# A change to a kernel

A Trainium2 kernel in raw Bass. Each change is traced through the code before it is run; then its result is given, and at the end why.

## The inputs

From the reference program:

~~~python
D_MODEL = 1024
BATCH = 1
SEQ = 1024
DEPTH = 2
DEC_BATCH = 8
DEC_SEQ = 16
PAST_LEN = 256
CHUNK = 64
HEAD_DIM = 64
A_HEADS = 6
A_KV_HEADS = 2
A_GROUP = A_HEADS // A_KV_HEADS
WINDOW = 128
WIN_CHUNKS = WINDOW // CHUNK
B_HEADS = 4
B_DIM = HEAD_DIM // 2
B_VDIM = 2 * B_DIM
C_HEADS = 6
MIX_WIDTH = A_HEADS * HEAD_DIM + B_HEADS * B_VDIM + C_HEADS * HEAD_DIM
IN_SIZES = (A_HEADS * HEAD_DIM, A_KV_HEADS * HEAD_DIM, A_KV_HEADS * HEAD_DIM,
            B_HEADS * 2 * B_DIM, B_HEADS * 2 * B_DIM, B_HEADS * B_VDIM,
            C_HEADS * HEAD_DIM, C_HEADS * HEAD_DIM, C_HEADS * HEAD_DIM, C_HEADS)
N_IN = sum(IN_SIZES)
IN_SPLITS = tuple(int(v) for v in np.cumsum(IN_SIZES)[:-1])
D_FF = -(-8 * D_MODEL // (3 * 256)) * 256
N_BUCKETS = 32
MAX_DISTANCE = 1024
QBLOCK = 128
RMS_EPS = 1e-6
NEG_INF = -1e30
FORGET_BIAS_MEAN = 2.0
kernel_name = "hymba_swa_diff_fox_streaming_step"
~~~

The reference program's inputs, by name, type and shape:

~~~text
x_prompt: float32 [1, 1024, 1024]
x_sample: float32 [8, 16, 1024]
cache_a_k: float32 [2, 8, 128, 2, 64]
cache_a_v: float32 [2, 8, 128, 2, 64]
cache_b_k: float32 [2, 8, 256, 4, 2, 32]
cache_b_v: float32 [2, 8, 256, 4, 64]
cache_c_k: float32 [2, 8, 256, 6, 64]
cache_c_v: float32 [2, 8, 256, 6, 64]
cache_c_logf: float32 [2, 8, 256, 6]
rel_bias_table: float32 [32, 10]
norm_mix: float32 [2, 1024]
w_in: float32 [2, 1024, 2566]
b_forget: float32 [2, 6]
q_norm_a: float32 [2, 64]
k_norm_a: float32 [2, 64]
sinks_a: float32 [2, 6]
q_norm_b: float32 [2, 32]
k_norm_b: float32 [2, 32]
lam_q1: float32 [2, 32]
lam_k1: float32 [2, 32]
lam_q2: float32 [2, 32]
lam_k2: float32 [2, 32]
subln_b: float32 [2, 64]
q_norm_c: float32 [2, 64]
k_norm_c: float32 [2, 64]
w_out: float32 [2, 1024, 1024]
norm_ffn: float32 [2, 1024]
w_gate: float32 [2, 1024, 2816]
w_up: float32 [2, 1024, 2816]
w_down: float32 [2, 2816, 1024]
~~~

## The kernel

This version passes the check below. Parts that the changes do not touch are left out, as marked.

~~~python
from contextlib import ExitStack
import numpy as np
import concourse.bass as bass
from concourse import mybir
P = 128
D_MODEL, SEQ, DEPTH, DEC_BATCH, DEC_SEQ, PAST = 1024, 1024, 2, 8, 16, 256
CHUNK, HEAD = 64, 64
A_HEADS, A_KV, B_HEADS, B_DIM, C_HEADS = 6, 2, 4, 32, 6
WINDOW = 128
D_FF = 2816
N_BUCKETS, MAX_DISTANCE = 32, 1024
EPS, NEG = 1e-6, -1e30
TP = SEQ // P
T = TP + 1
TOK = T * P
KD = D_MODEL // P
KF = D_FF // P
QA, KA, VA = 0, 384, 512
QB, KB, VB = 640, 896, 1152
QC, KC, VC = 1408, 1792, 2176
FZ = 2560
N_IN = FZ + C_HEADS
IN_BLOCKS = [(QA, 512), (VA, 384), (KB, 512), (QC, 384), (KC, 384), (VC, 384 + C_HEADS)]
NORMED = [(0, 8, HEAD), (128, 8, B_DIM), (0, 8, B_DIM), (0, 6, HEAD), (0, 6, HEAD), None]
GAINS = [("q_norm_a", 0, 6, HEAD, HEAD ** -0.5), ("k_norm_a", 384, 2, HEAD, None),
# ... lines 26 to 29 left out
REL = REL0 + P + 1
# ... lines 31 to 60 left out
class Count:
    def __init__(self, sem, by=1):
        self.sem, self.by, self.n = sem, by, 0
# ... lines 64 to 67 left out
class Phase:
    def __init__(self, nc, name):
        self.nc, self.name, self.ctx, self.sems = nc, name, ExitStack(), []
    def sb(self, name, shape, dt=F32):
        return self.ctx.enter_context(self.nc.sbuf_tensor(f"{self.name}_{name}", shape, dt))
    def ps(self, name, shape):
        return self.ctx.enter_context(self.nc.psum_tensor(f"{self.name}_{name}", shape, F32))
    def sem(self, name):
        s = self.ctx.enter_context(self.nc.semaphore(f"{self.name}_{name}"))
        self.sems.append(s)
        return s
    def close(self):
        with self.nc.Block() as block:
            @block.gpsimd
            def _(pool):
                for s in self.sems:
                    pool.sem_clear(s)
        self.ctx.close()
def rows(dram, offset, pattern):
    return bass.AP(dram.tensor, dram.offset + offset, pattern)
def build(nc, t):
    with ExitStack() as ctx:
# ... lines 90 to 96 stand in the diff
            project(nc, t, k, layer)
            forget(nc, t, k, layer)
            attend(nc, t, k, layer)
            mix(nc, t, k, layer)
            feed(nc, t, k, layer)
        finish(nc, t, k)
def setup(nc, t, k):
    ph = Phase(nc, "set")
    heads = A_HEADS + B_HEADS
# ... lines 106 to 113 left out
    near = ph.sb("near", [P, heads, DEC_SEQ])
    batch = ph.sb("batch", [P, P])
    pr = ph.ps("pr", [P, 2, 3 * 512])
# ... lines 117 to 123 stand in the diff
        def _(sp):
            sp.dma_start(table[:], t["rel_bias_table"]).then_inc(loaded, 16)
            sp.dma_start(buckets[:], t["c_buckets"]).then_inc(loaded, 16)
            sp.dma_start(batch[:], t["c_batch"]).then_inc(loaded, 16)
            sp.dma_start(k["ident"][:], t["c_ident"]).then_inc(x_in, 16)
            sp.dma_start(k["x"][:, 0:TP, :], t["x_prompt"].rearrange("a (t p) d -> p (a t) d", p=P)).then_inc(x_in, 16)
            sp.dma_start(k["x"][:, TP, :], t["x_sample"].rearrange("b s d -> (b s) d")).then_inc(x_in, 16)
# ... lines 131 to 136 left out
            for h in range(heads):
                at = h * P * REL + REL0
                if h < A_HEADS:
                    sp.dma_start(tile_a[:, h, :], rows(t["bias_rows"], at - P, [[skew, P], [1, 2 * P]])).then_inc(tiles_in, 16)
                    sp.dma_start(samp_a[:, h, 0:P], rows(t["bias_rows"], at - P, [[0, DEC_BATCH], [skew, DEC_SEQ], [1, P]])).then_inc(tiles_in, 16)
                else:
                    sp.dma_start(tile_b[:, h - A_HEADS, :], rows(t["bias_rows"], at - SEQ + P, [[skew, P], [1, SEQ]])).then_inc(tiles_in, 16)
                    sp.dma_start(samp_b[:, h - A_HEADS, 0:PAST], rows(t["bias_rows"], at - PAST, [[0, DEC_BATCH], [skew, DEC_SEQ], [1, PAST]])).then_inc(tiles_in, 16)
                sp.dma_start(near[:, h, :], rows(t["bias_rows"], at, [[0, DEC_BATCH], [skew, DEC_SEQ], [1, DEC_SEQ]])).then_inc(tiles_in, 16)
            sp.wait_ge(tiles_done, 4)
            sp.dma_start(t["bias_a"].rearrange("h p c -> p h c"), tile_a[:]).then_inc(tiles_out, 16)
            sp.dma_start(t["bias_b"].rearrange("h p c -> p h c"), tile_b[:]).then_inc(tiles_out, 16)
# ... lines 149 to 155 stand in the diff
            for h in range(heads):
                if h >= 2:
                    pe.wait_ge(copied, h - 1)
                for a, b in cuts:
                    last = pe.matmul(pr[:, h % 2, a:b], wide[:, h, :], buckets[:, a:b], start=True, stop=True)
                last.then_inc(product, 1)
        @block.vector
        def _(dve):
# ... lines 164 to 174 left out
            for h in range(heads):
                out = samp_a[:, h, P:2 * P] if h < A_HEADS else samp_b[:, h - A_HEADS, PAST:PAST + P]
                last = dve.tensor_tensor(out.rearrange("p (b s) -> p b s", b=DEC_BATCH),
                                         batch[:].rearrange("p (b s) -> p b s", b=DEC_BATCH),
                                         near[:, h, :].unsqueeze(1).broadcast_to([P, DEC_BATCH, DEC_SEQ]), ALU.add)
            last.then_inc(tiles_done, 1)
    ph.close()
def split_hi(eng, hi, x):
# ... lines 183 to 283 stand in the diff
    out = [(t["qkv"][i * P:(i + 1) * P, c0:c0 + n], nat[:, 0:n])]
    prompt, sample = i < TP, i == TP
    for first, count, name, shape in ((KA, 128, "a_k", "h d"), (VA, 128, "a_v", "h d"), (KB, 256, "b_k", "h m d"),
                                      (VB, 256, "b_v", "h d"), (KC, 384, "c_k", "h d"), (VC, 384, "c_v", "h d")):
        if not c0 <= first < c0 + n:
            continue
        src = nat[:, first - c0:first - c0 + count]
        flat = f"({shape})"
        if sample:
            dst = t["s_" + name][layer].rearrange(f"b s {shape} -> b s {flat}")
            if name[0] == "a":
                dst = dst[:, WINDOW - DEC_SEQ:WINDOW, :]
                for b in range(DEC_BATCH):
                    out.append((dst[b], src[b * DEC_SEQ:(b + 1) * DEC_SEQ, :]))
            else:
                out.append((dst.rearrange("b s n -> (b s) n"), src))
        elif name[0] != "a" or i == TP - 1:
            dst = t["p_" + name][layer, 0].rearrange(f"s {shape} -> s {flat}")
            out.append((dst if name[0] == "a" else dst[i * P:(i + 1) * P, :], src))
# ... lines 303 to 364 stand in the diff
            sp.dma_start(t["p_c_logf"][layer, 0].rearrange("(t p) h -> p t h", p=P), k["logf"][:, 0:TP, :]).then_inc(f_stored, 16)
            sp.dma_start(t["s_c_logf"][layer].rearrange("b s h -> (b s) h"), k["logf"][:, TP, :]).then_inc(f_stored, 16)
# ... lines 367 to 448 stand in the diff
                    dve.wait_ge(stored[u % 4], stored_by(u - 4))
# ... lines 450 to 472 stand in the diff
                c, heads, width = NORMED[b]
                dve.wait_ge(rooted_h, m + 1)
                dve.reciprocal(rstd[:, m % 2, 0:heads], root[:, m % 2, 0:heads]).then_inc(inverse_h, 1)
# ... lines 476 to 487 stand in the diff
            dve.scalar_tensor_tensor(out=k["logf"][:], in0=z[:], scalar=0.0, in1=z_abs[:], op0=ALU.min, op1=ALU.subtract).then_inc(f_out, 1)
    ph.close()
def forget(nc, t, k, layer):
    ph = Phase(nc, "fgt")
    BH = DEC_BATCH * C_HEADS
# ... lines 493 to 512 left out
    logf = k["logf"]
    with nc.Block() as block:
        @block.sync
        def _(sp):
# ... lines 517 to 533 left out
        def _(pe):
# ... lines 535 to 552 left out
        def _(act):
            act.wait_ge(lam_prod, 1)
            act.activation(lam_e[:], lam_s[:], ACT.Exp).then_inc(lam_exp, 1)
# ... lines 556 to 569 left out
            dve.tensor_copy(k["cumq"][:], cols[:, 0:T * C_HEADS].rearrange("p (t h) -> p t h", t=T))
# ... lines 571 to 573 left out
    def __init__(self, index, kind, j):
        self.index, self.kind, self.j = index, kind, j
        self.D = B_DIM if kind == "B" else HEAD
        self.maps = P // self.D
        self.per_head = self.maps // 2
        self.packed = P // self.D
        self.nb = DEC_BATCH // self.packed
        self.halves = 1 if kind == "A" else PAST // P
        self.n_past = self.halves * P
        self.n_samp = self.n_past + P
        self.width = 2 * P if kind == "A" else SEQ
        self.tile = {"A": 0, "B": 3, "C": 5}[kind] + j
        self.q_row = {"A": lambda m: (j + 3 * m) * HEAD, "B": lambda m: 512 + j * P + m * B_DIM,
                      "C": lambda m: 1024 + j * P + m * HEAD}[kind]
        self.k_row = {"A": 384, "B": 768 + j * P, "C": 1408 + j * P}[kind]
        self.v_col = {"A": VA, "B": VB + j * P, "C": VC + j * P}[kind]
        self.past_chunks = self.maps * self.nb * self.halves // 4
# ... lines 591 to 596 left out
def attend(nc, t, k, layer):
    ph = Phase(nc, "att")
# ... lines 599 to 622 left out
    S, TR, O = ph.ps("S", [P, 2, SEQ]), ph.ps("TR", [P, 2, 512]), ph.ps("O", [P, 2, 512])
    qk_in, v_in, q_zeroed = ([ph.sem(f"{n}{i}") for i in range(2)] for n in ("qk_in", "v_in", "q_zeroed"))
    kp_in, vp_in, qpast_zeroed, qpast_in, const_in = (
        ph.sem(n) for n in ("kp_in", "vp_in", "qpast_zeroed", "qpast_in", "const_in"))
    prepared, masked, scored, biased, bias_ready, exped, sink_ready, inv_ready, weighed, normed = (
        ph.sem(n) for n in ("prepared", "masked", "scored", "biased", "bias_ready", "exped", "sink_ready", "inv_ready", "weighed", "normed"))
    turned, evacuated, multiplied, oT_ready, turned_back, taken_out = (
        ph.sem(n) for n in ("turned", "evacuated", "multiplied", "oT_ready", "turned_back", "taken_out"))
    steps, sub_squared, sub_mean, sub_rooted, sub_done, mix_stored = (
        ph.sem(n) for n in ("steps", "sub_squared", "sub_mean", "sub_rooted", "sub_done", "mix_stored"))
# ... lines 633 to 639 left out
    order = []
# ... lines 641 to 656 left out
    with nc.Block() as block:
# ... lines 658 to 728 left out
        def _(pool):
            for b in range(2):
                pool.memset(qT[:, b, 0:2, :], 0.0).then_inc(q_zeroed[b], 1)
            for g in groups:
                if g.index:
                    pool.wait_ge(scored, jobs_to[g.index * UG])
                pool.memset(qpast[:], 0.0).then_inc(qpast_zeroed, 1)
                if g.index + 1 < NG and groups[g.index + 1].kind == "B":
                    pool.memset(qT[:, (g.index + 1) % 2, :, :], 0.0).then_inc(q_zeroed[(g.index + 1) % 2], 1)
# ... lines 738 to 904 left out
        def _(dve):
# ... lines 906 to 912 left out
            dve.tensor_copy(ident_b[:], k["ident"][:]).then_inc(prepared, 1)
# ... lines 914 to 962 left out
            def take_out(u, late):
# ... lines 964 to 968 left out
                dst = mixn[:, g.index % 2, i, h * HEAD:(h + 1) * HEAD]
# ... lines 970 to 977 left out
            def sub_norm(g):
                rows_ = mixn[:, g.index % 2, :, :].rearrange("p t (h d) -> p (t h) d", d=HEAD)
                sq = sub_sq[:].rearrange("p t (h d) -> p (t h) d", d=HEAD)
# ... lines 981 to 1004 left out
    ph.close()
def mix(nc, t, k, layer):
    ph = Phase(nc, "mix")
# ... lines 1008 to 1014 stand in the diff
        @block.sync
        def _(sp):
            sp.dma_start(mixT[:], t["mixT"].rearrange("(g p) n -> p g n", p=P)).then_inc(w_in, 16)
            for j in range(3):
                for h in range(2):
                    r = (j + 3 * h) * HEAD
                    sp.dma_start(w[h * HEAD:(h + 1) * HEAD, j, :], src[r:r + HEAD, :]).then_inc(w_in, 16)
            for g in range(3, KD):
                sp.dma_start(w[:, g, :], src[g * P:(g + 1) * P, :]).then_inc(w_in, 16)
        @block.tensor
        def _(pe):
            pe.wait_ge(w_in, 16 * pieces)
            for u in range(2 * T):
                i, c = divmod(u, 2)
                if u >= 4:
                    pe.wait_ge(added, u - 3)
                for g in range(KD):
                    last = pe.matmul(acc[:, u % 4, :], mixT[:, g, i * P:(i + 1) * P], w[:, g, c * 512:(c + 1) * 512],
                                     start=(g == 0), stop=(g == KD - 1))
                last.then_inc(done, 1)
        @block.vector
        def _(dve):
            for u in range(2 * T):
                i, c = divmod(u, 2)
# ... lines 1039 to 1078 stand in the diff
    upped, activated, gated, a_high, a_cut, downed, added = (
        ph.sem(n) for n in ("upped", "activated", "gated", "a_high", "a_cut", "downed", "added"))
    src = {"g": t["w_gate"][layer].rearrange("(k p) n -> p k n", p=P),
           "u": t["w_up"][layer].rearrange("(k p) n -> p k n", p=P)}
    def steps(eng, step):
        step(0, 0)
        step(1, 1)
        with eng.Fori(1, KF // 2 - 1) as pair:
            for q in range(2):
                step(2 * pair + q, q)
        step(KF - 2, 0)
# ... lines 1090 to 1099 stand in the diff
            def load(n, f):
                if not at(f, 0):
                    sp.wait_ge(cut[n], f)
                piece = t["w_down"][layer][bass.ds(f * P, P), :] if n == "d" else src[n][:, :, bass.ds(f * P, P)]
                sp.dma_start(raw[n][:], piece).then_inc(came[n], 16)
            def step(f, q):
                if not at(f, KF - 1):
# ... lines 1107 to 1112 stand in the diff
        @block.tensor
        def _(pe):
            def ups(f, q):
# ... lines 1116 to 1121 stand in the diff
                    for which, w in ((0, "g"), (1, "u")):
                        if n == 0:
                            pe.wait_ge(cut[w], f + 1)
                        for c in range(KD):
                            last = three_passes(pe, up[:, b, which, 0:384], hi[w][:, q, c, :], lo[w][:, q, c, :],
                                                h_hi[:, c, span], h_lo[:, c, span], c == 0, c == KD - 1)
                    last.then_inc(upped, 1)
            def downs(f, q):
                pe.wait_ge(cut["d"], f + 1)
                pe.wait_ge(a_cut, f * NT + NT)
                for n in range(ND):
# ... lines 1133 to 1135 left out
                    tok, col = slice(i * P, (i + 1) * P), slice(c * 512, (c + 1) * 512)
# ... lines 1137 to 1145 left out
        def _(act):
            def raise_weight(n, f, q):
                act.wait_ge(came[n], f * 16 + 16)
                if not at(f, 0, 1):
                    act.wait_ge(*((downed, (f - 1) * ND) if n == "d" else (upped, (f - 1) * NT)))
                split_hi(act, hi[n][:, q], raw[n][:]).then_inc(high[n], 1)
            def step(f, q):
# ... lines 1153 to 1156 left out
                for n in range(NT):
                    v = f * NT + n
                    b = (q * NT + n) % 2
                    span = slice(n * 384, (n + 1) * 384)
                    act.wait_ge(upped, v + 1)
                    if not (at(f, 0) and n < 2):
                        act.wait_ge(gated, v - 1)
# ... lines 1164 to 1172 stand in the diff
                dve.wait_ge(high[n], f + 1)
                split_lo(dve, lo[n][:, q], raw[n][:], hi[n][:, q]).then_inc(cut[n], 1)
            def add(f, q):
                for n in range(ND):
                    i, c = divmod(n, 2)
                    x = k["x"][:, i, c * 512:(c + 1) * 512]
                    dve.wait_ge(downed, f * ND + n + 1)
                    dve.tensor_tensor(x, x, down[:, (q * ND + n) % 4, :], ALU.add).then_inc(added, 1)
            def step(f, q):
# ... lines 1182 to 1185 left out
                for n in range(NT):
                    v = f * NT + n
                    b = (q * NT + n) % 2
                    span = slice(n * 384, (n + 1) * 384)
# ... lines 1190 to 1192 left out
                    if n == 0 and not at(f, 0, 1):
                        dve.wait_ge(downed, (f - 1) * ND)
                    dve.tensor_tensor(a32[:, b, :], sg[:, b, :], up[:, b, 1, 0:384], ALU.mult).then_inc(gated, 1)
                    dve.wait_ge(gated, v + 1)
                    dve.wait_ge(a_high, v + 1)
# ... lines 1198 to 1209 stand in the diff
    with nc.Block() as block:
        @block.sync
        def _(sp):
            sp.dma_start(t["y_prompt"].rearrange("a (t p) d -> p (a t) d", p=P), k["x"][:, 0:TP, :]).then_inc(y_out, 16)
            sp.dma_start(t["y_sample"].rearrange("b s d -> (b s) d"), k["x"][:, TP, :]).then_inc(y_out, 16)
            sp.wait_ge(y_out, 32)
# ... lines 1216 to 1251 left out
~~~

## The check

Each version is built for the chip and then run in the instruction-level simulator with its race detector on. The run must end, and the outputs must be finite and agree with the reference within bounds. A version can fail by a data race, a semaphore race, a deadlock, NaN or inf, wrong values, a read of memory that it has not written, or a refusal by the build. The simulator fills memory that was never written with NaN and refuses most reads of bytes that still belong to an earlier tile.

## Change 1, to the kernel above

~~~diff
--- before.py
+++ after.py
@@ -90,7 +90,7 @@
         def sb(name, shape, dt=F32):
             return ctx.enter_context(nc.sbuf_tensor(name, shape, dt))
         k = {"x": sb("x", [P, T, D_MODEL]), "ident": sb("ident", [P, P]),
-             "logf": sb("logf", [P, T, C_HEADS]), "cumq": sb("cumq", [P, T, C_HEADS]),
+             "ms": sb("ms", [P, T]), "logf": sb("logf", [P, T, C_HEADS]), "cumq": sb("cumq", [P, T, C_HEADS]),
              "lam": sb("lam", [P, 1])}
         setup(nc, t, k)
         with nc.Fori(0, DEPTH) as layer:
@@ -117,7 +117,8 @@
     loaded, widened, product, copied = ph.sem("loaded"), ph.sem("widened"), ph.sem("product"), ph.sem("copied")
     tiles_in, tiles_done, tiles_out = (ph.sem(n) for n in ("tiles_in", "tiles_done", "tiles_out"))
     rows_out = [ph.sem(f"rows_out{i}") for i in range(2)]
-    x_in = ph.sem("x_in")
+    x_in, squared = ph.sem("x_in"), ph.sem("squared")
+    squares = ph.sb("squares", [P, D_MODEL])
     cuts = [(c, min(c + 512, REL)) for c in range(0, REL, 512)]
     with nc.Block() as block:
         @block.sync
@@ -149,7 +150,13 @@
             sp.dma_start(t["bias_sa"].rearrange("h p c -> p h c"), samp_a[:]).then_inc(tiles_out, 16)
             sp.dma_start(t["bias_sb"].rearrange("h p c -> p h c"), samp_b[:]).then_inc(tiles_out, 16)
             sp.wait_ge(tiles_out, 64)
-            sp.wait_ge(x_in, 48)
+        @block.scalar
+        def _(act):
+            act.wait_ge(x_in, 48)
+            for i in range(T):
+                if i:
+                    act.wait_ge(squared, i)
+                act.activation(squares[:], k["x"][:, i, :], ACT.Square, accum_out=k["ms"][:, i:i + 1]).then_inc(squared, 1)
         @block.tensor
         def _(pe):
             pe.wait_ge(widened, 1)
@@ -183,101 +190,55 @@
     return eng.activation(hi, x, ACT.Copy)
 def split_lo(eng, lo, x, hi):
     return eng.tensor_tensor(lo, x, hi.bitcast(F32), ALU.subtract)
-def norm_transpose(ph, k, gain_row, h_hi, h_lo, h32):
-    squares = ph.sb("squares", [P, D_MODEL])
-    ms = ph.sb("ms", [P, T])
-    root = ph.sb("root", [P, T])
-    rstd = ph.sb("rstd", [P, T])
-    xn = ph.sb("xn", [P, 2, D_MODEL])
-    pt = ph.ps("pt", [P, 2, D_MODEL])
-    summed, shifted, rooted, scaled = (ph.sem(n) for n in ("summed", "shifted", "rooted", "scaled"))
-    normed, turned, gained, hi_made, ready = (ph.sem(n) for n in ("normed", "turned", "h_gained", "h_hi_made", "h_ready"))
-    x = k["x"]
-    def act(eng):
-        for i in range(T):
-            if i:
-                eng.wait_ge(summed, i)
-            eng.activation(squares[:], x[:, i, :], ACT.Square, accum_out=ms[:, i:i + 1]).then_inc(summed, 1)
-        eng.wait_ge(shifted, 1)
-        eng.activation(root[:], ms[:], ACT.Sqrt).then_inc(rooted, 1)
-        eng.wait_ge(scaled, 1)
-        for i in range(T + 2):
-            if i < T:
-                if i >= 2:
-                    eng.wait_ge(turned, i - 1)
-                eng.activation(xn[:, i % 2, :], x[:, i, :], ACT.Copy, scale=rstd[:, i:i + 1]).then_inc(normed, 1)
-            if i >= 2:
-                j = i - 2
-                eng.wait_ge(gained, j + 1)
-                split_hi(eng, h_hi[:, :, j * P:(j + 1) * P], h32[:, j % 2, :].rearrange("p (k n) -> p k n", k=KD)).then_inc(hi_made, 1)
-    def dve(eng):
-        eng.wait_ge(summed, T)
-        eng.tensor_scalar(ms[:], ms[:], 1.0 / D_MODEL, EPS, ALU.mult, ALU.add).then_inc(shifted, 1)
-        eng.wait_ge(rooted, 1)
-        eng.reciprocal(rstd[:], root[:]).then_inc(scaled, 1)
-        for i in range(T + 1):
-            if i < T:
-                eng.wait_ge(turned, i + 1)
-                if i >= 2:
-                    eng.wait_ge(ready, i - 1)
-                eng.tensor_tensor(h32[:, i % 2, :].rearrange("p (k n) -> p k n", k=KD),
-                                  pt[:, i % 2, :].rearrange("p (k n) -> p k n", k=KD),
-                                  gain_row[:].unsqueeze(2).broadcast_to([P, KD, P]), ALU.mult).then_inc(gained, 1)
-            if i >= 1:
-                j = i - 1
-                span = slice(j * P, (j + 1) * P)
-                eng.wait_ge(gained, j + 1)
-                eng.wait_ge(hi_made, j + 1)
-                split_lo(eng, h_lo[:, :, span], h32[:, j % 2, :].rearrange("p (k n) -> p k n", k=KD), h_hi[:, :, span]).then_inc(ready, 1)
-    def pe(eng):
-        for i in range(T):
-            eng.wait_ge(normed, i + 1)
-            if i >= 2:
-                eng.wait_ge(gained, i - 1)
-            for c in range(KD):
-                last = eng.transpose(pt[:, i % 2, c * P:(c + 1) * P], xn[:, i % 2, c * P:(c + 1) * P], k["ident"][:])
-            last.then_inc(turned, 1)
-    return {"act": act, "dve": dve, "pe": pe, "ready": ready, "pt": pt}
-def norm_transpose_one(ph, k, gain_row, hT):
-    squares = ph.sb("squares", [P, D_MODEL])
-    ms = ph.sb("ms", [P, T])
-    root = ph.sb("root", [P, T])
-    rstd = ph.sb("rstd", [P, T])
-    xn = ph.sb("xn", [P, 2, D_MODEL])
-    pt = ph.ps("pt", [P, 2, D_MODEL])
-    summed, shifted, rooted, scaled = (ph.sem(n) for n in ("summed", "shifted", "rooted", "scaled"))
-    normed, turned, ready = (ph.sem(n) for n in ("normed", "turned", "h_ready"))
-    x = k["x"]
-    def act(eng):
-        for i in range(T):
-            if i:
-                eng.wait_ge(summed, i)
-            eng.activation(squares[:], x[:, i, :], ACT.Square, accum_out=ms[:, i:i + 1]).then_inc(summed, 1)
-        eng.wait_ge(shifted, 1)
-        eng.activation(root[:], ms[:], ACT.Sqrt).then_inc(rooted, 1)
-        eng.wait_ge(scaled, 1)
-        for i in range(T):
-            if i >= 2:
-                eng.wait_ge(turned, i - 1)
-            eng.activation(xn[:, i % 2, :], x[:, i, :], ACT.Copy, scale=rstd[:, i:i + 1]).then_inc(normed, 1)
-    def dve(eng):
-        eng.wait_ge(summed, T)
-        eng.tensor_scalar(ms[:], ms[:], 1.0 / D_MODEL, EPS, ALU.mult, ALU.add).then_inc(shifted, 1)
-        eng.wait_ge(rooted, 1)
-        eng.reciprocal(rstd[:], root[:]).then_inc(scaled, 1)
-        for i in range(T):
-            eng.wait_ge(turned, i + 1)
-            eng.tensor_tensor(hT[:, :, i * P:(i + 1) * P], pt[:, i % 2, :].rearrange("p (k n) -> p k n", k=KD),
-                              gain_row[:].unsqueeze(2).broadcast_to([P, KD, P]), ALU.mult).then_inc(ready, 1)
-    def pe(eng):
-        for i in range(T):
-            eng.wait_ge(normed, i + 1)
-            if i >= 2:
-                eng.wait_ge(ready, i - 1)
-            for c in range(KD):
-                last = eng.transpose(pt[:, i % 2, c * P:(c + 1) * P], xn[:, i % 2, c * P:(c + 1) * P], k["ident"][:])
-            last.then_inc(turned, 1)
-    return {"act": act, "dve": dve, "pe": pe, "ready": ready, "pt": pt}
+class NormTranspose:
+    def __init__(self, ph, k, gain_row, h_hi, h_lo, xn, h32, pt):
+        self.k, self.gain_row, self.h_hi, self.h_lo, self.xn, self.h32, self.pt = k, gain_row, h_hi, h_lo, xn, h32, pt
+        self.mean, self.root, self.rstd = (ph.sb(n, [P, T]) for n in ("mean", "root", "rstd"))
+        self.shifted, self.rooted, self.scaled = (ph.sem(n) for n in ("h_shifted", "h_rooted", "h_scaled"))
+        self.normed, self.turned, self.gained, self.hi_made, self.ready = (
+            ph.sem(n) for n in ("h_normed", "h_turned", "h_gained", "h_hi_made", "h_ready"))
+    def parts(self, i):
+        span = slice(i * P, (i + 1) * P)
+        return (self.h32[:, i % 2, :].rearrange("p (k n) -> p k n", k=KD), self.h_hi[:, :, span], self.h_lo[:, :, span])
+    def dve_start(self, dve):
+        dve.tensor_scalar(self.mean[:], self.k["ms"][:], 1.0 / D_MODEL, EPS, ALU.mult, ALU.add).then_inc(self.shifted, 1)
+    def act_start(self, act):
+        act.wait_ge(self.shifted, 1)
+        act.activation(self.root[:], self.mean[:], ACT.Sqrt).then_inc(self.rooted, 1)
+    def dve_scales(self, dve):
+        dve.wait_ge(self.rooted, 1)
+        dve.reciprocal(self.rstd[:], self.root[:]).then_inc(self.scaled, 1)
+    def act_norm(self, act, i):
+        act.wait_ge(self.scaled, 1)
+        if i >= 2:
+            act.wait_ge(self.turned, i - 1)
+        act.activation(self.xn[:, i % 2, :], self.k["x"][:, i, :], ACT.Copy, scale=self.rstd[:, i:i + 1]).then_inc(self.normed, 1)
+    def pe_turn(self, pe, i):
+        pe.wait_ge(self.normed, i + 1)
+        if i >= 2:
+            pe.wait_ge(self.gained, i - 1)
+        for c in range(KD):
+            last = pe.transpose(self.pt[:, i % 2, c * P:(c + 1) * P], self.xn[:, i % 2, c * P:(c + 1) * P], self.k["ident"][:])
+        last.then_inc(self.turned, 1)
+    def dve_gain(self, dve, i):
+        dve.wait_ge(self.turned, i + 1)
+        if i >= 2:
+            dve.wait_ge(self.ready, i - 1)
+        dve.tensor_tensor(self.parts(i)[0], self.pt[:, i % 2, :].rearrange("p (k n) -> p k n", k=KD),
+                          self.gain_row[:].unsqueeze(2).broadcast_to([P, KD, P]), ALU.mult).then_inc(self.gained, 1)
+    def act_hi(self, act, i):
+        h, hi, _ = self.parts(i)
+        act.wait_ge(self.gained, i + 1)
+        split_hi(act, hi, h).then_inc(self.hi_made, 1)
+    def dve_lo(self, dve, i):
+        h, hi, lo = self.parts(i)
+        dve.wait_ge(self.gained, i + 1)
+        dve.wait_ge(self.hi_made, i + 1)
+        split_lo(dve, lo, h, hi).then_inc(self.ready, 1)
+def three_passes(pe, out, l_hi, l_lo, r_hi, r_lo, first, final):
+    pe.matmul(out, l_hi, r_hi, start=first, stop=False)
+    pe.matmul(out, l_hi, r_lo, start=False, stop=False)
+    return pe.matmul(out, l_lo, r_hi, start=False, stop=final)
 def stores(t, layer, block, i, nat):
     c0, n = IN_BLOCKS[block]
     n = min(n, FZ - c0)
@@ -303,62 +264,89 @@
     return out
 def project(nc, t, k, layer):
     ph = Phase(nc, "prj")
-    hT = ph.sb("hT", [P, KD, TOK])
+    h_hi, h_lo = ph.sb("h_hi", [P, KD, TOK], F32R), ph.sb("h_lo", [P, KD, TOK], F32R)
     gain = ph.sb("gain", [P, KD])
-    w = ph.sb("w", [P, 2, KD, 512])
+    RAW, RING = 3, 12
+    LEAD = 2
+    w_raw = ph.sb("w_raw", [P, RAW, 512])
+    w_hi, w_lo = ph.sb("w_hi", [P, RING, 512], F32R), ph.sb("w_lo", [P, RING, 512], F32R)
     qk_gain = ph.sb("qk_gain", [P, 1792])
     bf = ph.sb("bf", [P, C_HEADS])
     sq = ph.sb("sq", [P, 2, 512])
     ms, root, rstd = (ph.sb(n, [P, 2, 8]) for n in ("head_ms", "head_root", "head_rstd"))
     nat = ph.sb("nat", [P, 4, 512])
     z, z_abs, z_exp = (ph.sb(n, [P, T, C_HEADS]) for n in ("z", "z_abs", "z_exp"))
-    tT = ph.sb("tT", [P, 2, 4, P])
-    acc = ph.ps("acc", [P, 4, 512])
-    parts = norm_transpose_one(ph, k, gain, hT)
-    g_in, w_even, w_odd, done = (ph.sem(n) for n in ("g_in", "w_even", "w_odd", "done"))
-    w_in = (w_even, w_odd)
+    tT = ph.sb("tT", [P, 4, 512])
+    acc = ph.ps("acc", [P, 2, 512])
+    turn = ph.ps("turn", [P, 2, 512])
+    pt = ph.ps("pt", [P, 2, D_MODEL])
+    norm = NormTranspose(ph, k, gain, h_hi, h_lo, ph.sb("xn", [P, 2, D_MODEL]), ph.sb("h32", [P, 2, D_MODEL]), pt)
+    g_in, qg_in, done = ph.sem("g_in"), ph.sem("qg_in"), ph.sem("done")
+    w_came = [ph.sem(f"w_came{i}") for i in range(RAW)]
+    w_high, w_cut, w_used = (ph.sem(n) for n in ("w_high", "w_cut", "w_used"))
     squared, summed_h, shifted_h, rooted_h, inverse_h, gained, made = (
         ph.sem(n) for n in ("squared", "summed_h", "shifted_h", "rooted_h", "inverse_h", "gained", "made"))
     stored = [ph.sem(f"stored{i}") for i in range(4)]
     scaled_q, f_sum, f_abs, f_exp, f_ln, f_out, f_stored, rolled = (
         ph.sem(n) for n in ("scaled_q", "f_sum", "f_abs", "f_exp", "f_ln", "f_out", "f_stored", "rolled"))
     turned_qk, taken_qk = ph.sem("turned_qk"), ph.sem("taken_qk")
-    qk_stored = [ph.sem(f"qk_stored{i}") for i in range(2)]
+    qk_stored = [ph.sem(f"qk_stored{i}") for i in range(4)]
     work = [(b, i) for b in range(len(IN_BLOCKS)) for i in range(T)]
     normed_units = [u for u, (b, i) in enumerate(work) if NORMED[b]]
     n_stores = [len(stores(t, layer, b, i, nat[:, 0, :])) for b, i in work]
     src = t["w_in"][layer].rearrange("(k p) n -> p k n", p=P)
     def stored_by(u):
         return 16 * sum(n_stores[v] for v in range(u % 4, u + 1, 4))
+    NB, NW, SLOTS = len(IN_BLOCKS), len(work), len(IN_BLOCKS) * KD
+    order = [sum(bool(NORMED[v[0]]) for v in work[:u]) for u in range(NW)]
+    def splits_at(u):
+        b, i = work[u]
+        first = (b + 1) * KD
+        return [] if b == NB - 1 else [first + i] if i < RING - KD else [*range(first + RING - KD, first + KD)] if i == T - 1 else []
     with nc.Block() as block:
         @block.sync
         def _(sp):
-            with nc.allow_non_contiguous_dma(reason="gain vectors"):
-                sp.dma_start(gain[:], t["norm_mix"][layer].rearrange("(k p) -> p k", p=P)).then_inc(g_in, 16)
-            for name, c, heads, width, _ in GAINS:
-                sp.dma_start(qk_gain[:, c:c + heads * width].rearrange("p (h d) -> p h d", d=width),
-                             t[name][layer].unsqueeze(0).unsqueeze(0).broadcast_to([P, heads, width])).then_inc(g_in, 16)
-            sp.dma_start(bf[:], t["b_forget"][layer].unsqueeze(0).broadcast_to([P, C_HEADS])).then_inc(g_in, 16)
-            for kv in "kv":
-                sp.dma_start(t[f"s_a_{kv}"][layer, :, 0:WINDOW - DEC_SEQ], t[f"cache_a_{kv}"][layer, :, DEC_SEQ:WINDOW]).then_inc(rolled, 16)
+            def load(s):
+                b, c = divmod(s, KD)
+                c0, n = IN_BLOCKS[b]
+                if s >= RAW:
+                    sp.wait_ge(w_cut, s - RAW + 1)
+                sp.dma_start(w_raw[:, s % RAW, 0:n], src[:, c, c0:c0 + n]).then_inc(w_came[s % RAW], 16)
             def store_turned(m):
                 b, i = work[normed_units[m]]
                 n = NORMED[b][1] * NORMED[b][2] // P
                 sp.wait_ge(taken_qk, m + 1)
                 dst = t["qkT"][GAIN_AT[b]:GAIN_AT[b] + n * P, i * P:(i + 1) * P].rearrange("(x p) n -> p x n", p=P)
-                sp.dma_start(dst, tT[:, m % 2, 0:n, :]).then_inc(qk_stored[m % 2], 16)
+                sp.dma_start(dst, tT[:, m % 4, 0:n * P].rearrange("p (x n) -> p x n", n=P)).then_inc(qk_stored[m % 4], 16)
+            for s in range(RAW):
+                load(s)
+            with nc.allow_non_contiguous_dma(reason="gain vectors"):
+                sp.dma_start(gain[:], t["norm_mix"][layer].rearrange("(k p) -> p k", p=P)).then_inc(g_in, 16)
+            for s in range(RAW, KD):
+                load(s)
+            for name, c, heads, width, _ in GAINS:
+                sp.dma_start(qk_gain[:, c:c + heads * width].rearrange("p (h d) -> p h d", d=width),
+                             t[name][layer].unsqueeze(0).unsqueeze(0).broadcast_to([P, heads, width])).then_inc(qg_in, 16)
+            sp.dma_start(bf[:], t["b_forget"][layer].unsqueeze(0).broadcast_to([P, C_HEADS])).then_inc(qg_in, 16)
+            for s in range(KD, KD + RAW):
+                load(s)
+            for kv in "kv":
+                sp.dma_start(t[f"s_a_{kv}"][layer, :, 0:WINDOW - DEC_SEQ], t[f"cache_a_{kv}"][layer, :, DEC_SEQ:WINDOW]).then_inc(rolled, 16)
             for u, (b, i) in enumerate(work):
+                for s in (splits_at(0) if u == 0 else []) + (splits_at(u + 1) if u + 1 < NW else []):
+                    if s + RAW < SLOTS:
+                        load(s + RAW)
                 if NORMED[b]:
-                    sp.wait_ge(made, sum(bool(NORMED[v[0]]) for v in work[:u + 1]))
+                    sp.wait_ge(made, order[u] + 1)
                 else:
                     sp.wait_ge(gained, u + 1)
                 for dst, rows_ in stores(t, layer, b, i, nat[:, u % 4, :]):
                     sp.dma_start(dst, rows_).then_inc(stored[u % 4], 16)
-                if 2 <= u < len(normed_units) + 2:
-                    store_turned(u - 2)
-            for m in range(2):
-                sp.wait_ge(qk_stored[m], 16 * len(range(m, len(normed_units), 2)))
-            for u in range(len(work) - 4, len(work)):
+                if 1 <= u < len(normed_units) + 1:
+                    store_turned(u - 1)
+            for m in range(4):
+                sp.wait_ge(qk_stored[m], 16 * len(range(m, len(normed_units), 4)))
+            for u in range(NW - 4, NW):
                 sp.wait_ge(stored[u % 4], stored_by(u))
             sp.wait_ge(rolled, 32)
             sp.wait_ge(f_out, 1)
@@ -367,82 +355,111 @@
             sp.wait_ge(f_stored, 32)
         @block.tensor
         def _(pe):
-            parts["pe"](pe)
-            pe.wait_ge(parts["ready"], T)
             def turn_rows(m):
                 b, i = work[normed_units[m]]
                 c, heads, width = NORMED[b]
                 pe.wait_ge(made, m + 1)
-                if m >= 4:
-                    pe.wait_ge(taken_qk, m - 3)
+                if m >= 2:
+                    pe.wait_ge(taken_qk, m - 1)
                 for x in range(heads * width // P):
-                    last = pe.transpose(parts["pt"][:, m % 4 // 2, m % 2 * 512 + x * P:m % 2 * 512 + (x + 1) * P],
+                    last = pe.transpose(turn[:, m % 2, x * P:(x + 1) * P],
                                         nat[:, normed_units[m] % 4, c + x * P:c + (x + 1) * P], k["ident"][:])
                 last.then_inc(turned_qk, 1)
+            for i in range(LEAD):
+                norm.pe_turn(pe, i)
             for u, (b, i) in enumerate(work):
+                if u + LEAD < T:
+                    norm.pe_turn(pe, u + LEAD)
                 n = IN_BLOCKS[b][1]
-                if i == 0:
-                    pe.wait_ge(w_in[b % 2], 16 * (b // 2 + 1))
-                if u >= 4:
-                    pe.wait_ge(gained, u - 3)
+                if b == 0:
+                    pe.wait_ge(norm.ready, i + 1)
+                if u >= 2:
+                    pe.wait_ge(gained, u - 1)
+                tok = slice(i * P, (i + 1) * P)
                 for c in range(KD):
-                    last = pe.matmul(acc[:, u % 4, 0:n], hT[:, c, i * P:(i + 1) * P], w[:, b % 2, c, 0:n],
-                                     start=(c == 0), stop=(c == KD - 1))
+                    s = b * KD + c
+                    if i == 0:
+                        pe.wait_ge(w_cut, s + 1)
+                    last = three_passes(pe, acc[:, u % 2, 0:n], h_hi[:, c, tok], h_lo[:, c, tok],
+                                        w_hi[:, s % RING, 0:n], w_lo[:, s % RING, 0:n], c == 0, c == KD - 1)
+                    if i == T - 1 and c < KD - 1:
+                        last.then_inc(w_used, 1)
                 last.then_inc(done, 1)
                 if 2 <= u < len(normed_units) + 2:
                     turn_rows(u - 2)
         @block.scalar
         def _(act):
+            def raise_weights(s):
+                n = IN_BLOCKS[s // KD][1]
+                act.wait_ge(w_came[s % RAW], 16 * (s // RAW + 1))
+                if s >= RING:
+                    b, c = divmod(s - RING, KD)
+                    if c < KD - 1:
+                        act.wait_ge(w_used, b * (KD - 1) + c + 1)
+                    else:
+                        act.wait_ge(done, (b + 1) * T)
+                split_hi(act, w_hi[:, s % RING, 0:n], w_raw[:, s % RAW, 0:n]).then_inc(w_high, 1)
             def take_turned(m):
                 b, i = work[normed_units[m]]
-                n = NORMED[b][1] * NORMED[b][2] // P
+                n = NORMED[b][1] * NORMED[b][2]
                 act.wait_ge(turned_qk, m + 1)
-                if m >= 2:
-                    act.wait_ge(qk_stored[m % 2], 16 * (m // 2))
-                act.activation(tT[:, m % 2, 0:n, :], parts["pt"][:, m % 4 // 2, m % 2 * 512:m % 2 * 512 + n * P].rearrange("p (x n) -> p x n", n=P),
-                               ACT.Copy).then_inc(taken_qk, 1)
-            def load_w(b):
-                c, n = IN_BLOCKS[b]
-                act.dma_start(w[:, b % 2, :, 0:n], src[:, :, c:c + n]).then_inc(w_in[b % 2], 16)
-            load_w(0)
-            load_w(1)
-            parts["act"](act)
-            m = 0
-            for u, (b, i) in enumerate(work):
-                if i == 0 and 1 <= b < len(IN_BLOCKS) - 1:
-                    act.wait_ge(done, u)
-                    load_w(b + 1)
+                if m >= 4:
+                    act.wait_ge(qk_stored[m % 4], 16 * (m // 4))
+                act.activation(tT[:, m % 4, 0:n], turn[:, m % 2, 0:n], ACT.Copy).then_inc(taken_qk, 1)
+            def unit(u):
+                for s in splits_at(u):
+                    raise_weights(s)
+                b, i = work[u]
+                m = order[u]
+                if NORMED[b]:
+                    c, heads, width = NORMED[b]
+                    span = slice(c, c + heads * width)
+                    act.wait_ge(done, u + 1)
+                    if m >= 2:
+                        act.wait_ge(summed_h, m - 1)
+                    act.activation(sq[:, m % 2, span], acc[:, u % 2, span], ACT.Square).then_inc(squared, 1)
                 if 2 <= u < len(normed_units) + 2:
                     take_turned(u - 2)
-                if not NORMED[b]:
-                    continue
-                c, heads, width = NORMED[b]
-                span = slice(c, c + heads * width)
-                act.wait_ge(done, u + 1)
-                if m >= 2:
-                    act.wait_ge(summed_h, m - 1)
-                act.activation(sq[:, m % 2, span], acc[:, u % 4, span], ACT.Square).then_inc(squared, 1)
-                act.wait_ge(shifted_h, m + 1)
-                if m >= 2:
-                    act.wait_ge(inverse_h, m - 1)
-                act.activation(root[:, m % 2, 0:heads], ms[:, m % 2, 0:heads], ACT.Sqrt).then_inc(rooted_h, 1)
-                m += 1
+                if NORMED[b]:
+                    act.wait_ge(shifted_h, m + 1)
+                    if m >= 2:
+                        act.wait_ge(inverse_h, m - 1)
+                    act.activation(root[:, m % 2, 0:heads], ms[:, m % 2, 0:heads], ACT.Sqrt).then_inc(rooted_h, 1)
+            norm.act_start(act)
+            for i in range(T + LEAD + 1):
+                if i < T:
+                    norm.act_norm(act, i)
+                for s in range(3 * i, min(3 * i + 3, KD)):
+                    raise_weights(s)
+                if 1 <= i <= T:
+                    norm.act_hi(act, i - 1)
+                if i >= LEAD + 1:
+                    unit(i - LEAD - 1)
+            for u in range(T, NW):
+                unit(u)
             act.wait_ge(f_abs, 1)
             act.activation(z_exp[:], z_abs[:], ACT.Exp, scale=-1.0).then_inc(f_exp, 1)
             act.wait_ge(f_exp, 1)
             act.activation(z_abs[:], z_exp[:], ACT.Ln, bias=1.0).then_inc(f_ln, 1)
         @block.vector
         def _(dve):
-            dve.wait_ge(g_in, 128)
-            parts["dve"](dve)
-            for name, c, heads, width, scale in GAINS:
-                if scale:
-                    span = qk_gain[:, c:c + heads * width]
-                    last = dve.tensor_scalar(span, span, scale, None, ALU.mult)
-            last.then_inc(scaled_q, 1)
-            dve.wait_ge(scaled_q, 1)
-            def read_out(u, m):
+            def cut_weights(s):
+                n = IN_BLOCKS[s // KD][1]
+                dve.wait_ge(w_high, s + 1)
+                split_lo(dve, w_lo[:, s % RING, 0:n], w_raw[:, s % RAW, 0:n], w_hi[:, s % RING, 0:n]).then_inc(w_cut, 1)
+            def scale_gains():
+                dve.wait_ge(qg_in, 112)
+                for name, c, heads, width, scale in GAINS:
+                    if scale:
+                        span = qk_gain[:, c:c + heads * width]
+                        last = dve.tensor_scalar(span, span, scale, None, ALU.mult)
+                last.then_inc(scaled_q, 1)
+                dve.wait_ge(scaled_q, 1)
+            def read_out(u):
+                for s in splits_at(u):
+                    cut_weights(s)
                 b, i = work[u]
+                m = order[u]
                 n = IN_BLOCKS[b][1]
                 dve.wait_ge(done, u + 1)
                 if u >= 4:
@@ -450,23 +467,23 @@
                     if NORMED[work[u - 4][0]]:
                         dve.wait_ge(turned_qk, normed_units.index(u - 4) + 1)
                 if not NORMED[b]:
-                    dve.tensor_tensor(z[:, i, :], acc[:, u % 4, n - C_HEADS:n], bf[:], ALU.add).then_inc(f_sum, 1)
-                    dve.tensor_copy(nat[:, u % 4, 0:n - C_HEADS], acc[:, u % 4, 0:n - C_HEADS]).then_inc(gained, 1)
+                    dve.tensor_tensor(z[:, i, :], acc[:, u % 2, n - C_HEADS:n], bf[:], ALU.add).then_inc(f_sum, 1)
+                    dve.tensor_copy(nat[:, u % 4, 0:n - C_HEADS], acc[:, u % 2, 0:n - C_HEADS]).then_inc(gained, 1)
                     return
                 c, heads, width = NORMED[b]
                 e = c + heads * width
                 dve.wait_ge(squared, m + 1)
                 for a_, e_ in ((0, c), (e, n)):
                     if a_ < e_:
-                        dve.tensor_copy(nat[:, u % 4, a_:e_], acc[:, u % 4, a_:e_])
+                        dve.tensor_copy(nat[:, u % 4, a_:e_], acc[:, u % 2, a_:e_])
                 g = GAIN_AT[b]
-                dve.tensor_tensor(nat[:, u % 4, c:e], acc[:, u % 4, c:e], qk_gain[:, g:g + heads * width], ALU.mult).then_inc(gained, 1)
+                dve.tensor_tensor(nat[:, u % 4, c:e], acc[:, u % 2, c:e], qk_gain[:, g:g + heads * width], ALU.mult).then_inc(gained, 1)
                 dve.tensor_reduce(ms[:, m % 2, 0:heads], sq[:, m % 2, c:e].rearrange("p (h d) -> p h d", d=width), AX.X, ALU.add).then_inc(summed_h, 1)
                 dve.wait_ge(summed_h, m + 1)
                 dve.tensor_scalar(ms[:, m % 2, 0:heads], ms[:, m % 2, 0:heads], 1.0 / width, EPS, ALU.mult, ALU.add).then_inc(shifted_h, 1)
-            def finish_rows(u, m):
+            def finish_rows(u):
                 b, i = work[u]
-                n = IN_BLOCKS[b][1]
+                m = order[u]
                 dve.wait_ge(gained, u + 1)
                 if not NORMED[b]:
                     return
@@ -476,12 +493,26 @@
                 dve.wait_ge(inverse_h, m + 1)
                 view = nat[:, u % 4, c:c + heads * width].rearrange("p (h d) -> p h d", d=width)
                 dve.tensor_tensor(view, view, rstd[:, m % 2, 0:heads].unsqueeze(2).broadcast_to([P, heads, width]), ALU.mult).then_inc(made, 1)
-            order = [sum(bool(NORMED[v[0]]) for v in work[:u]) for u in range(len(work))]
-            for u in range(len(work) + 1):
-                if u < len(work):
-                    read_out(u, order[u])
-                if u >= 1:
-                    finish_rows(u - 1, order[u - 1])
+            norm.dve_start(dve)
+            norm.dve_scales(dve)
+            dve.wait_ge(g_in, 16)
+            for i in range(T + LEAD + 1):
+                if i < T:
+                    norm.dve_gain(dve, i)
+                for s in range(3 * i, min(3 * i + 3, KD)):
+                    cut_weights(s)
+                if 1 <= i <= T:
+                    norm.dve_lo(dve, i - 1)
+                if i == LEAD + 1:
+                    scale_gains()
+                if i >= LEAD + 1:
+                    read_out(i - LEAD - 1)
+                if i >= LEAD + 2:
+                    finish_rows(i - LEAD - 2)
+            for u in range(T, NW + 1):
+                if u < NW:
+                    read_out(u)
+                finish_rows(u - 1)
             dve.wait_ge(f_sum, T)
             dve.scalar_tensor_tensor(out=z_abs[:], in0=z[:], scalar=-1.0, in1=z[:], op0=ALU.mult, op1=ALU.max).then_inc(f_abs, 1)
             dve.wait_ge(f_ln, 1)
@@ -1008,7 +1039,8 @@
     w = ph.sb("w", [P, KD, D_MODEL])
     mixT = ph.sb("mixT", [P, KD, TOK])
     acc = ph.ps("acc", [P, 4, 512])
-    w_in, done, added = (ph.sem(n) for n in ("w_in", "done", "added"))
+    w_in, done, added, squared = (ph.sem(n) for n in ("w_in", "done", "added", "squared"))
+    squares = ph.sb("squares", [P, D_MODEL])
     src = t["w_out"][layer]
     pieces = 1 + 2 * 3 + 5
     with nc.Block() as block:
@@ -1039,40 +1071,31 @@
                 x = k["x"][:, i, c * 512:(c + 1) * 512]
                 dve.wait_ge(done, u + 1)
                 dve.tensor_tensor(x, x, acc[:, u % 4, :], ALU.add).then_inc(added, 1)
+        @block.scalar
+        def _(act):
+            for i in range(T):
+                act.wait_ge(added, 2 * i + 2)
+                if i:
+                    act.wait_ge(squared, i)
+                act.activation(squares[:], k["x"][:, i, :], ACT.Square, accum_out=k["ms"][:, i:i + 1]).then_inc(squared, 1)
     ph.close()
 def feed(nc, t, k, layer):
-    norm = Phase(nc, "nrm")
-    h_hi, h_lo = norm.sb("h_hi", [P, KD, TOK], F32R), norm.sb("h_lo", [P, KD, TOK], F32R)
-    gain = norm.sb("gain", [P, KD])
-    inner = Phase(nc, "nri")
-    parts = norm_transpose(inner, k, gain, h_hi, h_lo, inner.sb("h32", [P, 2, D_MODEL]))
-    g_in = inner.sem("g_in")
-    with nc.Block() as block:
-        @block.sync
-        def _(sp):
-            with nc.allow_non_contiguous_dma(reason="gain vector"):
-                sp.dma_start(gain[:], t["norm_ffn"][layer].rearrange("(k p) -> p k", p=P)).then_inc(g_in, 16)
-        @block.tensor
-        def _(pe):
-            parts["pe"](pe)
-        @block.scalar
-        def _(act):
-            parts["act"](act)
-        @block.vector
-        def _(dve):
-            dve.wait_ge(g_in, 16)
-            parts["dve"](dve)
-    inner.close()
     ph = Phase(nc, "ffn")
+    h_hi, h_lo = ph.sb("h_hi", [P, KD, TOK], F32R), ph.sb("h_lo", [P, KD, TOK], F32R)
+    gain = ph.sb("gain", [P, KD])
     NT = 3
     ND = 2 * T
     raw = {n: ph.sb(f"raw_{n}", shape) for n, shape in (("g", [P, KD, P]), ("u", [P, KD, P]), ("d", [P, D_MODEL]))}
     hi = {n: ph.sb(f"hi_{n}", [P, 2] + shape, F32R) for n, shape in (("g", [KD, P]), ("u", [KD, P]), ("d", [D_MODEL]))}
     lo = {n: ph.sb(f"lo_{n}", [P, 2] + shape, F32R) for n, shape in (("g", [KD, P]), ("u", [KD, P]), ("d", [D_MODEL]))}
-    sg, a32 = ph.sb("sg", [P, 2, 384]), ph.sb("a32", [P, 2, 384])
+    xn, h32 = ph.sb("xn", [P, 2, D_MODEL]), ph.sb("h32", [P, 2, D_MODEL])
+    sg, a32 = xn[:, 0, 0:768].rearrange("p (b n) -> p b n", b=2), xn[:, 1, 0:768].rearrange("p (b n) -> p b n", b=2)
+    squares = ph.sb("squares", [P, D_MODEL])
     a_hi, a_lo = ph.sb("a_hi", [P, 2, TOK], F32R), ph.sb("a_lo", [P, 2, TOK], F32R)
     up = ph.ps("up", [P, 2, 2, 512])
     down = ph.ps("down", [P, 4, 512])
+    norm = NormTranspose(ph, k, gain, h_hi, h_lo, xn, h32, down[:].rearrange("p (a b) n -> p a (b n)", a=2))
+    g_in, squared = ph.sem("g_in"), ph.sem("squared")
     came = {n: ph.sem(f"came_{n}") for n in "gud"}
     high = {n: ph.sem(f"high_{n}") for n in "gud"}
     cut = {n: ph.sem(f"cut_{n}") for n in "gud"}
@@ -1090,10 +1113,6 @@
         step(KF - 1, 1)
     def at(f, *tiles):
         return isinstance(f, int) and f in tiles
-    def three_passes(pe, out, l_hi, l_lo, r_hi, r_lo, first, final):
-        pe.matmul(out, l_hi, r_hi, start=first, stop=False)
-        pe.matmul(out, l_hi, r_lo, start=False, stop=False)
-        return pe.matmul(out, l_lo, r_hi, start=False, stop=final)
     with nc.Block() as block:
         @block.sync
         def _(sp):
@@ -1107,6 +1126,8 @@
                     load("g", f + 1)
                     load("u", f + 1)
                 load("d", f)
+            with nc.allow_non_contiguous_dma(reason="gain vector"):
+                sp.dma_start(gain[:], t["norm_ffn"][layer].rearrange("(k p) -> p k", p=P)).then_inc(g_in, 16)
             load("g", 0)
             load("u", 0)
             steps(sp, step)
@@ -1116,6 +1137,10 @@
                 for n in range(NT):
                     v = f * NT + n
                     b = (q * NT + n) % 2
+                    if at(f, 0):
+                        for i in range(3 * n + (n > 0), min(3 * n + 4, T)):
+                            norm.pe_turn(pe, i)
+                        pe.wait_ge(norm.ready, 3 * n + 3)
                     if not (at(f, 0) and n < 2):
                         pe.wait_ge(gated, v - 1)
                     span = slice(n * 384, (n + 1) * 384)
@@ -1164,9 +1189,23 @@
                     act.activation(sg[:, b, :], up[:, b, 0, 0:384], ACT.Silu).then_inc(activated, 1)
                     act.wait_ge(gated, v + 1)
                     split_hi(act, a_hi[:, q, span], a32[:, b, :]).then_inc(a_high, 1)
-            raise_weight("g", 0, 0)
-            raise_weight("u", 0, 0)
+            norm.act_start(act)
+            for i in range(T + 1):
+                if i < T:
+                    norm.act_norm(act, i)
+                if i == 1:
+                    raise_weight("g", 0, 0)
+                if i == 2:
+                    raise_weight("u", 0, 0)
+                if i >= 1:
+                    norm.act_hi(act, i - 1)
+            act.wait_ge(norm.turned, T)
             steps(act, step)
+            for i in range(T):
+                act.wait_ge(added, (KF - 1) * ND + 2 * i + 2)
+                if i:
+                    act.wait_ge(squared, i)
+                act.activation(squares[:], k["x"][:, i, :], ACT.Square, accum_out=k["ms"][:, i:i + 1]).then_inc(squared, 1)
         @block.vector
         def _(dve):
             def cut_weight(n, f, q):
@@ -1198,12 +1237,21 @@
                     split_lo(dve, a_lo[:, q, span], a32[:, b, :], a_hi[:, q, span]).then_inc(a_cut, 1)
                 if not at(f, 0):
                     add(f - 1, 1 - q)
-            cut_weight("g", 0, 0)
-            cut_weight("u", 0, 0)
+            norm.dve_start(dve)
+            norm.dve_scales(dve)
+            dve.wait_ge(g_in, 16)
+            for i in range(T + 1):
+                if i < T:
+                    norm.dve_gain(dve, i)
+                if i == 1:
+                    cut_weight("g", 0, 0)
+                if i == 2:
+                    cut_weight("u", 0, 0)
+                if i >= 1:
+                    norm.dve_lo(dve, i - 1)
             steps(dve, step)
             add(KF - 1, 1)
     ph.close()
-    norm.close()
 def finish(nc, t, k):
     ph = Phase(nc, "fin")
     y_out = ph.sem("y_out")
~~~

### Trace

1. The hunks in order.
 - `build`: new persistent `k["ms"]` [P, 9].
 - `setup`: `squares`, `squared`; SP's wait on `x_in` goes, and an ACT block waits 48 and fills `ms`.
 - The norm functions become `NormTranspose`, with `three_passes` moved to module level.
 - `project`: hi/lo weights in a 12-slot ring, 3 raw slots, `acc` cut to 2 banks, new `turn`, `tT` with 4 slots, new issue orders on SP, PE, ACT and DVE.
 - `mix`: an ACT block that squares x.
 - `feed`: one phase; `sg`/`a32` alias `xn`, `pt` aliases `down`; squares at the end.

2. Who writes `ms` before `dve_start` reads it? Layer 0's `project` reads what `setup` wrote for i = 0..8; `feed` reads what `mix` wrote; layer 1's `project` reads the tail of `feed`. In `mix`, `added >= 2*i+2` covers both column halves of row tile i. In `feed`, `added` reaches 22*18 = 396, and the tail waits 21*18+2i+2, from 380 to 396. That tail overwrites `ms` after `act_start` waited on `shifted`, so DVE's read is over. The removed SP wait is replaced by `act.wait_ge(x_in, 48)`, three DMAs, ident among them.

3. SBUF of `project`, bytes per partition. Persistent: 36864+512+36+216+216+4 = 37848. Phase: h_hi/h_lo 73728, gain 32, w_raw 6144, w_hi/w_lo 49152, qk_gain 7168, bf 24, sq 4096, head statistics 192, nat 8192, z tensors 648, tT 8192, xn and h32 16384, mean/root/rstd 108; together 174060. Total 211908. The Trainium skill's SBUF page gives 224 KiB less 16 KiB, about 208 KiB, so about 900 bytes remain; rounding the small tensors up to 32 bytes costs under 200. It fits narrowly.

4. SBUF of `feed`: 73728+32+12288+49152+16384+4096+18432+108 = 174220, with 37848 gives 212068, leaving about 760. It fits too. PSUM: `project` 2+2+4 = 8 banks; `feed` 4+4 = 8. `setup`'s other tensors are partly left out; its printed ones are far smaller.

5. Start of `project`: can the four queues interlock? SP issues loads 0..2 and gain, then load(3) waits `w_cut >= 1`. ACT at i=0: norm(0), raise 0..2. PE turns 0. DVE gains 0 (g_in 16 was issued earlier) and cuts 0..2, freeing loads 3..5. At i=1 raise/cut 3..5, hi(0), lo(0). At i=2 DVE's gain(2) needs `turned >= 3`; PE runs `pe_turn(2)` at u=0 before its matmuls. Cuts 6, 7 follow and PE's `w_cut >= 8` is met. At i=3 gain(3) needs turn(3), placed at PE u=1, after matmul u=0, which needs only ready 1 and the eight cuts. `scale_gains` needs 112 = 7 DMAs (the old 128 was gain, bf and six gains). No circle.

6. A middle trip, PE u=4. turn(6) needs normed 7, from ACT i=6, which follows unit(2); unit(2) needs turn_rows(0), done by PE at u=2. Matmul 4 needs ready 5 (DVE i=5) and `gained >= 3`, read_out(2), also DVE i=5. gain(5) there needs turn(5), PE u=3. turn_rows(2) needs made 3, finish_rows(2) at DVE i=6, whose gain(6) needs turn(6), already issued at the head of u=4. It runs through.

7. The weight ring. `splits_at` yields 8, 9, 10, 11 at units 0..3 and 12..15 at unit 8. raise(12) reuses slot 0 and waits `w_used >= 1`, incremented by PE in unit 8 after chunk 0's last reader. ACT waits there before unit 8's square; PE's unit 8 needs only ready 9 and `gained >= 7`, so no circle. Slot 7's reuse is s=19: divmod(7,8) gives c=7 and waits done 9. Last group, unit 44: s=44..47 wait `w_used` 29..32, as 4*7+1..4. `w_lo` is overwritten after `w_high(s)`, hence also after PE's reads.

8. Raw slots: load(s) waits `w_cut >= s-2`, so DVE has finished slab s-3, and ACT before it through `w_high`. Is a load ever issued too late for its raise? SP at u=7 issues 15..18; load(15) waits cut 13, needing raises 12 and 13, loaded earlier. load(18) waits cut 16, inside read_out(8), which does not depend on store 7. The final load is 47. Each `w_came[r]` has one DMA in flight, so 16*(s//3+1) is unambiguous.

9. `acc` shrank to two banks: matmul u waits `gained >= u-1`, which read_out(u-2) gives after `squared`, so ACT and DVE are both done. ACT's square and DVE's reads of one bank are ordered by `squared`; PE is on the other bank. `turn` bank m%2 waits `taken_qk >= m-1`. `pt` waits the norm's `gained`. No bank collision of the kind the Trainium skill's PSUM page describes.

10. `tT` has four slots: take_turned(m) waits `qk_stored[m%4] >= 16*(m//4)`, exact. store_turned(u-1) at SP u needs ACT unit(u+1), whose loads were issued at or before SP u. The last is m=44 at u=45, taken in ACT unit 46. The closing waits count 12, 11, 11, 11 stores, total 45. `gain`, `qk_gain` and `bf` are all waited on before use, so the clears at `close` meet no outstanding DMA.

11. `feed`: PE at f=0 turns 0..3, then 4..6, then 7..8, with ready 3, 6, 9. lo(2) sits behind gain(3) on DVE, which needs turn(3): included. lo(5) sits behind gain(6): included. cut g and u come at DVE i=1 and 2. n=2's `gated >= 1` comes after the norm loops, which by then have turned 9. No circle.

12. Aliases in `feed`. Could `sg` overwrite `xn` still read by PE? `act.wait_ge(norm.turned, T)` precedes `steps`. `a32` is written by DVE after gain(8), which waited turned 9. `down` is first written after `a_cut >= 3`, and DVE raises that after every gain read `pt`. A start=True matmul then replaces the transposes' bytes.

13. Operands: all f32r matmul operands come from `split_hi`/`split_lo` writing F32R tiles; widths are 512, 384 and 390, each within one bank. DVE takes at most one PSUM input per instruction. `mean` no longer rewrites `ms`, so its statistic is scaled once.

14. The faults looked for all close. The riskiest new access is the ring overwrite of `w_hi`, closed by `act.wait_ge(w_used, b * (KD - 1) + c + 1)`; the narrowest margin is SBUF, about 760 bytes in `feed`. The forecast is a pass, with the remaining doubt on that space margin.

Verdict before the run: it passes the check (chance of passing: 83 in 100).

### Result

The version passed the check.

## Why change 1 passed

A near version deadlocked:

~~~text
DeadlockException: Deadlock detected!
simulate(): machine quiescent with 12 timeline(s) still parked — deadlock:
  Core 0: DVE waits for ACT, ACT waits for SP, SP waits for DVE.
  The program has branches, so an instruction said to be still to come may never run.
  Core 0: DVE is stuck at I-3458 (TensorTensor, kernel.py:192): prj_w_high (Sem125) is 15 and must be >= 16. ACT I-2700 (Activation, kernel.py:190) adds 1 on each pass of its loop, and ACT is stuck in that loop at I-2832; 47 more instructions would add to it.
[cut]
~~~

From that version to this one:

~~~diff
--- before.py
+++ after.py
@@ -334,5 +334,5 @@
                 sp.dma_start(t[f"s_a_{kv}"][layer, :, 0:WINDOW - DEC_SEQ], t[f"cache_a_{kv}"][layer, :, DEC_SEQ:WINDOW]).then_inc(rolled, 16)
             for u, (b, i) in enumerate(work):
-                for s in splits_at(u):
+                for s in (splits_at(0) if u == 0 else []) + (splits_at(u + 1) if u + 1 < NW else []):
                     if s + RAW < SLOTS:
                         load(s + RAW)
@@ -1138,10 +1138,10 @@
                     v = f * NT + n
                     b = (q * NT + n) % 2
+                    if at(f, 0):
+                        for i in range(3 * n + (n > 0), min(3 * n + 4, T)):
+                            norm.pe_turn(pe, i)
+                        pe.wait_ge(norm.ready, 3 * n + 3)
                     if not (at(f, 0) and n < 2):
                         pe.wait_ge(gated, v - 1)
-                    if at(f, 0):
-                        for i in range(3 * n, 3 * n + 3):
-                            norm.pe_turn(pe, i)
-                        pe.wait_ge(norm.ready, 3 * n + 3)
                     span = slice(n * 384, (n + 1) * 384)
                     for which, w in ((0, "g"), (1, "u")):
~~~

The easiest place to break was the raw-slab prefetch on SP. Unit 8 must raise and cut slabs 12 to 15. On DVE, `read_out(8)` starts with those cuts, and `finish_rows(7)`, which gives `made >= 8`, comes after them. So slab 15 must be loaded before SP waits for `made` 8.

The passing line adds `splits_at(u + 1)`: at u = 7 SP issues loads 15 to 18 before `sp.wait_ge(made, order[u] + 1)`. load(15) needs `w_cut` 13, slab 12's cut; load(18) needs 16, slab 15's.

The near version took `splits_at(u)`, so load(15) came at u = 8, behind `made` 8. DVE waited for `prj_w_high` 16, ACT for slab 15 to arrive, SP for DVE. The message prints that ring and the count of 15 against 16; which SP wait was meant is likely `made`, as its line is cut. The rule comes from the code: queues wait in program order.

The near version also differs in `feed`. PE turned tiles 0 to 2, then waited `norm.ready` 3, while `norm.dve_lo(2)` sits behind `norm.dve_gain(3)`, which needs turn 3. That cycle was not run, as the run stopped in `project`. `range(3 * n + (n > 0), min(3 * n + 4, T))` turns tile 3 first.

On a chip. No chip run of this version is shown, and a pass in the simulator leaves that open.

The trace in hindsight. The forecast was right. Step 8 asked the deciding question and placed loads 15 to 18 at u = 7, but did not show that `made` 8 stands behind `read_out(8)`. Step 11 closed the `feed` cycle fully.

Step 8 is false in "load(15) waits cut 13, needing raises 12 and 13": a `w_cut` of 13 means slabs 0 to 12, so raise 12 suffices.

The byte sums of steps 3 and 4 recount to 211908 and 212068. The pass settles the space doubt for the build. Step 4's remark on `setup` and step 5's six gains rested on left-out lines.

To carry over. When a prefetch shares an in-order queue with store waits, check that each load is issued before the first wait whose producer sits, on another engine, behind the use of that load.
